# A change to a kernel

A Trainium2 kernel in raw Bass. Each change is traced through the code before it is run; then its result is given, and at the end why.

## The inputs

From the reference program:

~~~python
D_MODEL = 1024
BATCH = 1
SEQ = 512
DEPTH = 2
N_MIXERS = 2
N_CONV = (DEPTH + 1) // 2
N_ATTN = DEPTH // 2
CONV_WIDTH = 31
N_HEADS = 16
HEAD_DIM = D_MODEL // N_HEADS
BLOCK_Q = 128
PEER_HEADS = 8
PEER_DQ = 256
PEER_DQH = PEER_DQ // 2
N_KEYS = 128
N_EXPERTS = N_KEYS * N_KEYS
PEER_TOPK = 16
PEER_CHUNK = 128
ADA_CHUNKS = 6
EPS = 1e-6
kernel_name = 'hybrid_conv_stickbreak_peer_adaln'
_drawn_inputs = setup_inputs
def setup_inputs(seed: int = 0) -> dict:
    key = jax.random.key(seed)
    ks = jax.random.split(key, 24)
    D = D_MODEL
    n = jax.random.normal
    f = jnp.float32
    inv = D ** -0.5
    return {
        'x': n(ks[0], (BATCH, SEQ, D), f),
        'c': n(ks[1], (BATCH, D), f),
        'ada_w': n(ks[2], (DEPTH, D, ADA_CHUNKS * D), f) * (0.5 * inv),
        'ada_b': n(ks[3], (DEPTH, ADA_CHUNKS * D), f) * 0.01,
        'norm_mix_g': 1.0 + 0.02 * n(ks[4], (DEPTH, D), f),
        'norm_ffn_g': 1.0 + 0.02 * n(ks[5], (DEPTH, D), f),
        'cv_w_in': n(ks[6], (N_CONV, D, 2 * D), f) * inv,
        'cv_b_in': n(ks[7], (N_CONV, 2 * D), f) * 0.01,
        'cv_w_dw': n(ks[8], (N_CONV, CONV_WIDTH, D), f) * CONV_WIDTH ** -0.5,
        'cv_b_dw': n(ks[9], (N_CONV, D), f) * 0.01,
        'cv_ln_g': 1.0 + 0.02 * n(ks[10], (N_CONV, D), f),
        'cv_ln_b': n(ks[11], (N_CONV, D), f) * 0.01,
        'cv_w_out': n(ks[12], (N_CONV, D, D), f) * inv,
        'cv_b_out': n(ks[13], (N_CONV, D), f) * 0.01,
        'sb_w_qkv': n(ks[14], (N_ATTN, D, 3 * N_HEADS * HEAD_DIM), f) * inv,
        'sb_w_o': n(ks[15], (N_ATTN, N_HEADS * HEAD_DIM, D), f) * (N_HEADS * HEAD_DIM) ** -0.5,
        'pk_w_q': n(ks[16], (DEPTH, D, PEER_HEADS * PEER_DQ), f) * inv,
        'pk_keys': n(ks[17], (DEPTH, PEER_HEADS, 2, N_KEYS, PEER_DQH), f) * PEER_DQH ** -0.5,
        'pk_u': n(ks[18], (DEPTH, N_EXPERTS, D), f) * inv,
        'pk_v': n(ks[19], (DEPTH, N_EXPERTS, D), f),
        'final_g': 1.0 + 0.02 * n(ks[20], (D,), f),
    }
def setup_inputs(seed=0):
    import zlib
    import numpy as np
    out = dict(_drawn_inputs(seed))
    spreads = {}
    factors = {'norm_mix_g': 2.736,
     'cv_b_in': 4.221,
     'cv_b_dw': 3.205,
     'cv_ln_g': 2.922,
     'cv_ln_b': 4.126,
     'cv_b_out': 3.014,
     'final_g': 2.939}
    for name, (base, spread) in spreads.items():
        noise = np.random.default_rng([zlib.crc32(name.encode()), seed]).standard_normal(out[name].shape)
        drawn = base * np.exp(spread * noise) if base else spread * noise
        out[name] = __import__('jax').numpy.asarray(drawn.astype(out[name].dtype))
    for name, factor in factors.items():
        out[name] = (out[name] * factor).astype(out[name].dtype)
    return out
~~~

## The kernel

This version passes the check below. Parts that the changes do not touch are left out, as marked.

~~~python
from contextlib import ExitStack, contextmanager
import concourse.bass as bass
from concourse import mybir
F32 = mybir.dt.float32
I32 = mybir.dt.int32
U32 = mybir.dt.uint32
ALU = mybir.AluOpType
ACT = mybir.ActivationFunctionType
AX = mybir.AxisListType
P = 128
D = 1024
SEQ = 512
DEPTH = 2
KB = D // P
TILES = SEQ // P
HALF = 2 * P
# ... lines 17 to 20 left out
PH = 8
NK = 128
# ... lines 23 to 26 left out
NC = 256
CHUNK = KB * NC
UR = 8
VR = 4
BATCH = 8
# ... lines 32 to 39 left out
COLS = {}
_at = 0
for _name, _n in (("c", KB), ("g_mix", DEPTH * KB), ("g_ffn", DEPTH * KB), ("b_in", 2 * KB), ("w_dw", KB * WIDTH),
                  ("b_dw", KB), ("ln_g", KB), ("ln_b", KB)):
    COLS[_name] = (_at, _n)
    _at += _n
N_COLS = _at
ADA_CHUNKS = 6 * D // NC
# ... lines 48 to 66 stand in the diff
        self.engine, self.sem, self.met, self.count, self.static = engine, sem, met, 0, 0
    def apart(self):
        self.engine.sem_inc(self.met, 1)
    def __call__(self, instruction):
        instruction.then_inc(self.sem, 1)
        self.count = self.count + 1
        self.static += 1
        self.engine.wait_ge(self.sem, self.count)
    def behind(self, instruction):
        instruction.then_inc(self.sem, 1)
        self.engine.wait_ge(self.sem, self.count)
        self.count = self.count + 1
        self.static += 1
    def free(self, instruction):
        instruction.then_inc(self.sem, 1)
        self.count = self.count + 1
        self.static += 1
    def settle(self):
        self.engine.wait_ge(self.sem, self.count)
# ... lines 86 to 92 left out
        self.count, self.static = base + times * per, static + times * per
assert GROUP * ROUND <= 512 and BATCHES % 2 == 0 and SPARE * QUAD == GROUP and QUAD * ROUND == HALF
def build(nc, a, out):
    with ExitStack() as ctx:
# ... lines 97 to 100 left out
        def sem(name):
            return ctx.enter_context(nc.semaphore(name))
# ... lines 103 to 106 left out
        u_rows = sb("u_rows", [P, UR, D])
        v_rows = sb("v_rows", [P, VR, D])
        weights = sb("weights", [P, 2, CHUNK])
# ... lines 110 to 117 left out
        ada_rows = sb("ada_rows", [P, NC])
        ada_bias = sb("ada_bias", [ADA_CHUNKS, NC])
        ident = sb("ident", [P, P])
        strips = sb("strips", [P, STRIP])
# ... lines 122 to 146 left out
        gate_max = sb("gate_max", [P, 2, 2, PH])
        gate_sum = sb("gate_sum", [P, 2, 2, PH])
        gate_inv = sb("gate_inv", [P, 2, 2, PH])
        xn = scratch[:, 0:D]
        qs = scratch[:, D:2 * D].rearrange("p (s n) -> p s n", s=2)
        y_tmps = scratch[:, 2 * D:3 * D].rearrange("p (c n) -> p c n", c=2)
        y_tmp = scratch[:, 2 * D + 512:3 * D]
        hot2 = scratch[:, 0:2 * GROUP * NK].rearrange("p (s t n) -> p s t n", s=2, t=GROUP)
        hot1 = scratch[:, 2 * GROUP * NK:2 * GROUP * (NK + ROUND)].rearrange("p (s t n) -> p s t n", s=2, t=GROUP)
# ... lines 156 to 163 stand in the diff
        h_w = u_rows[:, 6:8, :].rearrange("p r n -> p (r n)").rearrange("p (k t) -> p k t", k=KB)
        columns_of = [h_t, h_w]
        keys_t = region[:, 0:4096].rearrange("p (k t) -> p k t", k=KB)
# ... lines 167 to 171 left out
        PAST = WIDTH - 1
# ... lines 173 to 180 left out
        rank_room = [[r[:, tt * 1024:(tt + 1) * 1024] for tt in range(2)]
                     for r in (region[:, 10240:12288], u_rows[:, 2:4, :].rearrange("p r n -> p (r n)"))]
        gates_0 = region[:, SPARE * HALF:].rearrange("p (i t) -> p i t", t=HALF)
        gates_1 = region[:, 0:ROUND * HALF].rearrange("p (q i r) -> p q i r", i=ROUND, r=QUAD)
        out_e = [ps(f"out_e{i}") for i in range(4)]
        acc = [ps("acc0"), ps("acc1")]
        mid = [ps("mid0"), ps("mid1")]
        mean, var = out_e[1][:, 0:HALF], out_e[2][:, 0:HALF]
        def col(name, i=None, n=1):
            at, size = COLS[name]
            return cols[:, at:at + size] if i is None else cols[:, i + at:i + at + n]
        cols_in, x_in, b_out_in, g_ffn_in, final_in, keys_in = map(
            sem, ("cols_in", "x_in", "b_out_in", "g_ffn_in", "final_in", "keys_in"))
# ... lines 194 to 201 stand in the diff
                  "rows_ready", "rows_done"))
        root_ready, rstd_ready, xn_ready, xn_t_full, h_t_ready, h_rows_ready = map(
            sem, ("root_ready", "rstd_ready", "xn_ready", "xn_t_full", "h_t_ready", "h_rows_ready"))
        conv_ready, mean_full, centred, squared, var_full, dev_ready, normed, silu_ready = map(
            sem, ("conv_ready", "mean_full", "centred", "squared", "var_full", "dev_ready", "normed", "silu_ready"))
        scores_full, scores_ready = map(sem, ("scores_full", "scores_ready"))
        best_ready, exp_ready, picks_ready = map(sem, ("best_ready", "exp_ready", "picks_ready"))
        z_full, sigs_ready, a_ready, a_t_full, a_t_ready, o_full, o_ready = map(
            sem, ("z_full", "sigs_ready", "a_ready", "a_t_full", "a_t_ready", "o_full", "o_ready"))
        u_in = [sem(f"u_in{i}") for i in range(UR)]
        v_in = [sem(f"v_in{i}") for i in range(VR)]
        u_used, v_used = sem("u_used"), sem("v_used")
        dots_ready, gelu_ready, acts_ready, x_dense, x_gather = map(
            sem, ("dots_ready", "gelu_ready", "acts_ready", "x_dense", "x_gather"))
        utab_in = [sem(f"utab_in{i}") for i in range(2)]
        vtab_in = [sem(f"vtab_in{i}") for i in range(2)]
        picks_t_full, picks_t_ready, hots_ready, gates_full, gates_ready = map(
            sem, ("picks_t_full", "picks_t_ready", "hots_ready", "gates_full", "gates_ready"))
        e_dots_full, e_gelu_ready, e_act_ready, vtab_used, e_out_full = map(
            sem, ("e_dots_full", "e_gelu_ready", "e_act_ready", "vtab_used", "e_out_full"))
        act_steps, dve_steps, pool_steps = sem("act_steps"), sem("dve_steps"), sem("pool_steps")
        pool_waits_met, dve_waits_met = sem("pool_waits_met"), sem("dve_waits_met")
        out_ready, stored = sem("out_ready"), sem("stored")
# ... lines 225 to 233 stand in the diff
            return ((l * 2 + which) * 2 + h) * 2 + tt
        N_NORMS = 4 * 2 * DEPTH
        PK = {(l, h): half_no(l, h) * 8 for l in range(DEPTH) for h in range(2)}
# ... lines 237 to 239 left out
            return (l * ROUNDS + g) * ROUND + i
        @block.sync
        def _(sp):
# ... lines 243 to 257 stand in the diff
                                 ).then_inc(utab_in[s], 16)
                def v_in_(i, s):
# ... lines 260 to 266 stand in the diff
                u_in_(2, 0)
                def pair(i, more):
                    for s in range(2):
                        n = i * 2 + s + dense_no(l, 0)
                        if s == 0 or more:
                            sp.wait_ge(e_dots_full, n)
                            u_in_(i * 2 + (s + 1), 1 - s)
                        sp.wait_ge(vtab_used, n - 1)
                        v_in_(i * 2 + s, s)
# ... lines 276 to 296 stand in the diff
                    tables(0)
                if at == ("qkv", 1, 0, QKV[1]):
                    sp.wait_ge(e_act_ready, NK)
                    sp.dma_start(g_ffn_row, a["g_ffn"][1, :].partition_broadcast(P)).then_inc(g_ffn_in, 16)
                if at == ("qkv", 1, 0, QKV[5]):
                    sp.wait_ge(u_used, 2 * PICKS + U_CREDIT)
                    sp.dma_start(sub_keys, a["keys1"]).then_inc(keys_in, 16)
            tables(1)
            sp.wait_ge(e_act_ready, DEPTH * NK)
            sp.dma_start(final_row, a["final_g"].partition_broadcast(P)).then_inc(final_in, 16)
            for t in range(TILES):
                sp.wait_ge(out_ready, t + 1)
                sp.dma_start(out[t * P:(t + 1) * P, :], x[:, t, :]).then_inc(stored, 16)
            sp.wait_ge(stored, 16 * TILES)
        @block.gpsimd
        def _(pool):
# ... lines 313 to 334 left out
            def u_row(q, b, par, r):
                pool.wait_ge(u_used, (b + q * BATCHES) * BATCH + (r + 1 + U_CREDIT - UR))
# ... lines 337 to 339 left out
            def v_row(q, b, par, r):
                pool.wait_ge(v_used, (b + q * BATCHES) * BATCH + (r + 1 + V_CREDIT - VR))
                steps.apart()
                nc.gpsimd.indirect_dma_start(v_rows[:, r % VR, :], None, a["pk_v"], bass.IndirectOffsetOnAxis(
                    ap=idx_now[:, 1, par, r:r + 1], axis=0)).then_inc(v_in[r % VR], 16)
# ... lines 345 to 357 left out
            for q in range(2 * DEPTH):
                if q % 2 == 0:
                    l = q // 2
                    pool.wait_ge(picks_ready, 4 * l + 4)
                    pool.wait_ge(scores_full, PK[l, 1] + 8)
# ... lines 363 to 371 left out
        def _(pe):
            pe.sem_inc(acc_free, CREDIT)
            pe.sem_inc(scores_ready, CREDIT)
# ... lines 375 to 381 stand in the diff
            def by_token(stage, l, h, i, lhs, bias=None):
                w, to = chunk_in(stage, l, h, i)
                for tt in range(2):
                    if bias is not None:
                        nc.tensor.matmul(to[:, tt * NC:(tt + 1) * NC], ones_row[0:1, :], bias[0:1, i * NC:(i + 1) * NC],
                                         start=True, stop=False)
                    for k in range(KB):
                        last = nc.tensor.matmul(to[:, tt * NC:(tt + 1) * NC], lhs(k, tt), w[:, k * NC:(k + 1) * NC],
                                                start=k == 0 and bias is None, stop=k == KB - 1)
                last.then_inc(acc_full, 1)
            def by_channel(stage, l, h, i):
                w, to = chunk_in(stage, l, h, i)
                for c in range(2):
                    for k in range(KB):
                        last = nc.tensor.matmul(to[:, c * HALF:(c + 1) * HALF], w[:, k * NC + c * P:k * NC + (c + 1) * P],
                                                columns_of[h][:, k, :], start=k == 0, stop=k == KB - 1)
                last.then_inc(acc_full, 1)
# ... lines 399 to 411 left out
            def ada_chunk(n, chunk, to, first):
                window = STRIP - 1 - n
                for k in range(KB):
                    at = k % STRIPS * STRIP
                    last = nc.tensor.matmul(to[at:at + STRIP, 0:NC], c_pad[:, k, window:window + STRIP],
# ... lines 417 to 426 stand in the diff
                                 ).then_inc(ada_full, 1)
            def spread_columns(part, to):
                pe.wait_ge(ada_ready, part + 1)
                pe.wait_ge(strips_ready, 1)
                for c in range(2):
# ... lines 432 to 450 stand in the diff
                    for k in (2 * i, 2 * i + 1):
                        last = nc.tensor.matmul(mean, ones_mean[:, :], c_ts[h][:, k, :], start=k == 0, stop=k == KB - 1)
                if i == KB // 2 - 1:
# ... lines 454 to 466 left out
            def score(l, h, i):
                n = i + PK[l, h]
                pe.wait_ge(acc_free, free("pk", l, h, i))
                pe.wait_ge(scores_ready, n + 1)
                for tt in range(2):
                    for c in range(2):
                        at = tt * 2 * NK + c * NK
                        last = nc.tensor.matmul(mid[i % 2][:, at:at + NK], qs[:, i % 2, c * HALF + tt * P:c * HALF + (tt + 1) * P],
                                                sub_keys[:, i * (2 * NK) + c * NK:i * (2 * NK) + (c + 1) * NK], start=True, stop=True)
                last.then_inc(scores_full, 1)
            def select(l, h, between={}):
                normed_columns(l, h, 1)
# ... lines 479 to 486 stand in the diff
                        between[i]()
                score(l, h, PH - 1)
            def project(h, j, kind):
                if kind < 2:
                    by_channel("qkv", 1, h, kind * 4 + j)
                else:
                    by_token("qkv", 1, h, 8 + j, lambda k, tt: columns_of[h][:, k, tt * P:(tt + 1) * P])
            def first_attention():
                def logits(head):
                    p, e = head // 2, head % 2
                    if head % 4 == 0:
                        pe.wait_ge(acc_free, free("qkv", 1, 0, 4 + head // 4))
                    if head >= 2:
                        pe.wait_ge(sigs_ready, 2 * head - 2)
                    for tt in range(2):
                        n = (tt + 1) * P
                        nc.tensor.matmul(out_e[2 * e][:, tt * P:tt * P + n], q_t[e * HD:(e + 1) * HD, p, tt * P:(tt + 1) * P],
# ... lines 504 to 514 left out
                def head_out(head):
                    p, e = head // 2, head % 2
                    if head % 4 == 0:
                        pe.wait_ge(acc_free, free("qkv", 1, 0, 8 + head // 4))
# ... lines 519 to 536 left out
            def second_attention():
                pe.wait_ge(acc_free, free("qkv", 1, 1, QKV[-1]))
# ... lines 539 to 574 left out
            def peer(l):
                pe.wait_ge(picks_ready, 4 * l + 4)
                pe.wait_ge(mod_ready, 3)
                for m in range(3):
                    for tt in range(2):
                        src = pick_key[:, tt, m, :] if m < 2 else pick_gate[:, 0, tt, :]
                        at = m * HALF + tt * P
# ... lines 582 to 627 left out
                v_block(NK // 2 - 1, 0)
                v_block(NK // 2 - 1, 1)
                for c in range(4):
# ... lines 631 to 642 stand in the diff
            normed_columns(0, 0, 0)
            for i in range(8):
# ... lines 645 to 680 stand in the diff
            norm(1, 0, 1)
            select(1, 0)
            normed_columns(1, 1, 0)
# ... lines 684 to 692 left out
        def _(act):
# ... lines 694 to 697 left out
            def roots(h, t):
                for tt in range(2):
                    steps(nc.scalar.activation(xn[:, :], x[:, t + tt, :], ACT.Square, accum_out=sumsq[:, h, tt:tt + 1]))
                nc.scalar.activation(root[:, h, :], sumsq[:, h, :], ACT.Sqrt, scale=1.0 / D, bias=eps_col[:, :]).then_inc(root_ready, 1)
            def scaled(h, tt):
                nc.scalar.activation(xn[:, :], x[:, 2 * h + tt, :], ACT.Copy, scale=rstd[:, h, tt:tt + 1]).then_inc(xn_ready, 1)
            def squares(l, h, which):
                if which:
                    act.wait_ge(acc_free, free("out", l, h, 3))
                elif l == 0:
                    act.wait_ge(x_in, 16)
# ... lines 709 to 711 left out
            def norm(l, h, which):
                act.wait_ge(mod_ready, 3 if l else 1 + which)
                act.wait_ge(rstd_ready, norm_no(l, h, which, 0) // 2 + 1)
                for tt in range(2):
# ... lines 716 to 719 left out
                    for g in range(2):
                        act.wait_ge(xn_t_full, 2 * n + g + 1)
                        for j in range(4):
                            k = 4 * g + j
                            last = nc.scalar.activation(columns_of[h][:, k, tt * P:(tt + 1) * P], mid[g][:, j * P:(j + 1) * P],
# ... lines 725 to 738 stand in the diff
                                     bias=col("b_in", i)).then_inc(acc_free, 1)
            def square_dev(h):
                for n, blocks in enumerate(quarters):
# ... lines 742 to 746 left out
            def silu(h):
                for k in range(KB):
                    if k % (KB // 2) == 0:
                        act.wait_ge(normed, 2 * h + k // (KB // 2) + 1)
                    last = nc.scalar.activation(c_ts[h][:, k, :], c_ts[h][:, k, :], ACT.Silu, scale=col("ln_g", k), bias=col("ln_b", k))
# ... lines 752 to 758 stand in the diff
                      values[:, 2 * h:2 * h + 2, j * NC:(j + 1) * NC])[kind]
                nc.scalar.activation(to, two, ACT.Copy).then_inc(acc_free, 1)
            def first_attention():
                def sigmoids(head):
                    e = head % 2
                    for tt in range(2):
                        n = (tt + 1) * P
                        act.wait_ge(z_full, 2 * head + 2)
                        for to, sign in ((stay, -1), (beta, 1)):
                            last = nc.scalar.activation(to[:, e, tt, 0:n], out_e[2 * e][:, tt * P:tt * P + n], ACT.Sigmoid,
                                                        scale=sign * HD ** -0.5)
                        last.then_inc(sigs_ready, 1)
                def weights_t(head):
                    e = head % 2
                    for tt in range(2):
                        n = (tt + 1) * P
                        act.wait_ge(a_t_full, 2 * head + 2)
                        nc.scalar.activation(a_t[:, e, 0:tt + 1, tt * P:(tt + 1) * P],
                                             out_e[2 * e + 1][:, tt * P:tt * P + n].rearrange("p (j q) -> p j q", q=P), ACT.Copy
                                             ).then_inc(a_t_ready, 1)
                def head_out(head):
                    p, e = head // 2, head % 2
                    act.wait_ge(o_full, head + 1)
                    nc.scalar.activation(q_t[e * HD:(e + 1) * HD, p:p + 1, :],
                                         mid[e][e * HD:(e + 1) * HD, 0:HALF].unsqueeze(1), ACT.Copy).then_inc(o_ready, 1)
# ... lines 784 to 793 left out
            def second_attention():
                def sigmoids(head, e):
                    for tt in range(2):
                        n = (2 + tt + 1) * P
                        act.wait_ge(z_full, (head + HEADS) * 2 + (tt + 1))
                        for to, sign in ((stay, -1), (beta, 1)):
                            last = nc.scalar.activation(to[:, e, tt, 0:n], out_e[2 * e + tt][:, 0:n], ACT.Sigmoid, scale=sign * HD ** -0.5)
                        last.then_inc(sigs_ready, 1)
                def head_out(head, p, e, more):
                    if more:
                        sigmoids(head + 1, 1 - e)
                    for tt in range(2):
                        n = (2 + tt + 1) * P
                        act.wait_ge(a_t_full, (head + HEADS) * 2 + (tt + 1))
                        nc.scalar.activation(a_t[:, e, 0:n // P, tt * P:(tt + 1) * P],
                                             acc[tt][:, 0:n].rearrange("p (j q) -> p j q", q=P), ACT.Copy).then_inc(a_t_ready, 1)
                    act.wait_ge(o_full, head + (HEADS + 1))
                    nc.scalar.activation(q_t[e * HD:(e + 1) * HD, bass.ds(p, 1), :],
                                         mid[e][e * HD:(e + 1) * HD, 0:HALF].unsqueeze(1), ACT.Copy).then_inc(o_ready, 1)
                sigmoids(0, 0)
                with act.Fori(0, PAIRS - 1) as p:
                    for e in range(2):
                        head_out(p * 2 + e, p, e, True)
                for e in range(2):
# ... lines 818 to 824 stand in the diff
                                     mid[i % 2][:, :].rearrange("p (t n) -> p t n", t=2), ACT.Copy).then_inc(scores_ready, 1)
            def select(l, h, between={}):
                for i in range(PH):
# ... lines 828 to 832 left out
                take_scores(l, h, PH - 1)
# ... lines 834 to 838 left out
            def row_gelu(q, b):
                act.wait_ge(dots_ready, b + (q * BATCHES + 1))
                at = bass.ds(b * BATCH, BATCH)
                nc.scalar.activation(acts[:, at], dots[:, at], ACT.Gelu).then_inc(gelu_ready, 1)
            def peer(l):
                act.wait_ge(picks_t_full, l + 1)
                nc.scalar.activation(pick_t[:, 0:2, :].rearrange("p m t -> p (m t)"), mid[0][:, :], ACT.Copy)
                nc.scalar.activation(pick_t[:, 2, :], mid[1][:, 0:HALF], ACT.Copy).then_inc(picks_t_ready, 1)
# ... lines 847 to 861 left out
                for g in range(ROUNDS):
                    q = 2 * l + g
                    def blocks(b):
                        for n in range(PER_BATCH):
                            act.wait_ge(e_dots_full, b * PER_BATCH + (dense_no(l, g) + n + 1))
                            nc.scalar.activation(e_act[:, n % 2, :], acc[n % 2][:, 0:HALF], ACT.Gelu).then_inc(e_gelu_ready, 1)
# ... lines 868 to 875 left out
            def ada(part):
                act.wait_ge(ada_full, part + 1)
                nc.scalar.activation(ada_rows[:, :], out_e[part % 2][:, 0:NC], ACT.Copy).then_inc(ada_ready, 1)
            squares(0, 0, 0)
            squares(0, 1, 0)
            ada(0)
            norm(0, 0, 0)
            glu(0, 0)
            glu(0, 1)
            norm(0, 1, 0)
            for i in range(2, 8):
                glu(0, i)
# ... lines 888 to 906 stand in the diff
            norm(1, 0, 0)
# ... lines 908 to 914 stand in the diff
            norm(1, 0, 1)
            select(1, 0)
            for j in range(4):
# ... lines 918 to 937 left out
        def _(dve):
# ... lines 939 to 946 left out
            def spread_columns(part):
                dve.wait_ge(cols_full, part + 1)
                columns = mid[part % 2][:, 0:2 * ADA_CHUNKS].rearrange("p (c m k) -> p m k c", c=2, m=6)
                norms = ((0, 0, "g_mix"), (2, 3, "g_ffn"))[part:part + 1] or ((0, 0, "g_mix"), (2, 3, "g_ffn"))
                for to, m, _ in norms:
                    for r in range(2):
                        steps(nc.vector.tensor_copy(mod_cols[:, to + r, :].rearrange("p (k c) -> p k c", c=2), columns[:, m + r]))
                for to, _, g in norms:
                    last = stt_op(out=mod_cols[:, to + 1, :], in0=mod_cols[:, to + 1, :], scalar=1.0,
                                  in1=col(g, part // 2 * KB, KB), op0=ALU.add, op1=ALU.mult)
                last.then_inc(mod_ready, 1)
            def scale_row(l):
                dve.wait_ge(rows_ready, 8 * (l + 1))
# ... lines 960 to 962 left out
            def gather_rows(l, tt):
                dve.wait_ge(xn_ready, norm_no(l, 1, 1, tt) + 1)
# ... lines 965 to 971 stand in the diff
                steps(tt_op(both, acc[m % 2][:, :].rearrange("p (t n) -> p t n", t=2),
                            g1_row[:, at].unsqueeze(1).to_broadcast([P, 2, NC]), ALU.mult))
                to = x[:, 2 * h:2 * h + 2, at]
                tt_op(to, to, both, ALU.add).then_inc(acc_free, 1)
                dve.wait_ge(acc_free, free("out", l, h, i))
            def conv(h, i, taps):
                if taps[0] == 0:
                    for k in (2 * i, 2 * i + 1):
                        dve.wait_ge(acc_free, free("glu", 0, h, k))
                    now = u_t[:, 2 * i:2 * i + 2, PAST + h * HALF:PAST + (h + 1) * HALF]
                    steps(tt_op(now, now, c_ts[h][:, 2 * i:2 * i + 2, :], ALU.mult))
                for j in taps:
                    for k in (2 * i, 2 * i + 1):
                        to = c_ts[h][:, k, :]
                        seen = u_t[:, k, h * HALF + j:h * HALF + j + HALF]
                        tap = col("w_dw", k * WIDTH + j)
                        if j == 0:
                            steps.behind(ts_op(to, seen, tap, col("b_dw", k), ALU.mult, ALU.add))
# ... lines 990 to 1025 left out
            def rank(l, h, head):
# ... lines 1027 to 1041 left out
                def list_(tt, c):
                    at = head * (2 * NK) + c * NK
                    return scores[h][:, tt, at:at + NK]
                dve.wait_ge(scores_ready, PK[l, h] + head + 1 + CREDIT)
# ... lines 1046 to 1098 left out
            def weigh(q, b):
                dve.wait_ge(gelu_ready, b + (q * BATCHES + 1))
                at = bass.ds(b * BATCH, BATCH)
                tt_op(acts[:, at], acts[:, at], pick_gate[:, 1, q % 2, at], ALU.mult).then_inc(acts_ready, 1)
                dve.wait_ge(acts_ready, b + (q * BATCHES + 1))
            def v_add(q, b, r):
                n = (b + q * BATCHES) * BATCH + r
                dve.wait_ge(v_in[r % VR], (b + q * BATCHES) * (16 * BATCH // VR) + 16 * (r // VR + 1))
# ... lines 1107 to 1109 left out
            def add_gather(g, c):
                half = slice(c * 512, (c + 1) * 512)
                steps(tt_op(y_tmp[:, :], y[:, half], g2_row[:, half], ALU.mult))
                steps(tt_op(x[:, 2 + g, half], x[:, 2 + g, half], y_tmp[:, :], ALU.add))
            def peer(l):
                dve.wait_ge(picks_t_ready, l + 1)
                def hots(g, i, s):
# ... lines 1117 to 1123 left out
                    tt_op(hot2[:, s, :, :], iota_keys[:, :].unsqueeze(1).to_broadcast(full),
                          pick_t[:, 1, tokens].unsqueeze(2).to_broadcast(full), ALU.is_equal).then_inc(hots_ready, 1)
# ... lines 1126 to 1133 left out
                for g in range(ROUNDS):
                    q = 2 * l + g
                    steps(nc.vector.memset(y[:, :], 0.0))
                    dve.wait_ge(gates_ready, (l * ROUNDS + g + 1) * GROUPS + CREDIT)
# ... lines 1138 to 1160 left out
                    dve.wait_ge(gates_ready, (l + 1) * ROUNDS * GROUPS + CREDIT)
                    if g == ROUNDS - 1:
                        dve.wait_ge(e_out_full, l + 1)
                        for tt in range(2):
                            for c in range(2):
                                steps.behind(tt_op(y_tmps[:, c, :], out_e[2 * tt + c][:, :], g2_row[:, c * 512:(c + 1) * 512], ALU.mult))
                            for c in range(2):
                                half = slice(c * 512, (c + 1) * 512)
# ... lines 1169 to 1294 left out
~~~

## The check

Each version is built for the chip and then run in the instruction-level simulator with its race detector on. The run must end, and the outputs must be finite and agree with the reference within bounds. A version can fail by a data race, a semaphore race, a deadlock, NaN or inf, wrong values, a read of memory that it has not written, or a refusal by the build. The simulator fills memory that was never written with NaN and refuses most reads of bytes that still belong to an earlier tile.

## Change 1, to the kernel above

~~~diff
--- before.py
+++ after.py
@@ -48,19 +48,16 @@
 STRIP = 32
 STRIPS = P // STRIP
 NOW = 8
-ASIDE = NOW - 2
 QKV = [kind * 4 + j for j in range(4) for kind in range(3)]
-def beside(stage, half, count, first):
-    return [c for i in range(count) for c in ((stage, 0, half, i), ("ada", 1, 0, first + i))]
-CHAIN = ([("ada", 0, 0, 0), ("ada", 0, 0, 1)] +
-         [c for i in range(8) for c in (("glu", 0, 0, i), ("ada", 0, 0, NOW + 2 * i), ("ada", 0, 0, NOW + 2 * i + 1))] +
-         [("glu", 0, 1, i) for i in range(8)] +
-         beside("out", 0, 4, 0) + beside("pk", 0, 8, 4) + beside("out", 1, 4, 12) + beside("pk", 1, 8, 16) +
-         [(*c[:2], h, i) for h in range(2) for c, k in ((("qkv", 1), QKV), (("out", 1), range(4)), (("pk", 1), range(8)))
-          for i in k])
+CHAIN = ([("glu", 0, h, i) for h in range(2) for i in range(8)] +
+         [(c, 0, h, i) for h in range(2) for c, k in (("out", 4), ("pk", 8)) for i in range(k)] +
+         [(c, 1, h, i) for h in range(2) for c, k in (("qkv", QKV), ("out", range(4)), ("pk", range(8))) for i in k])
 NUMBER = {_c: _n for _n, _c in enumerate(CHAIN)}
-IN_ACC = {_c: _n for _n, _c in enumerate(_c for _c in CHAIN if _c[0] != "ada")}
-OF_ADA = {_c: _n for _n, _c in enumerate(_c for _c in CHAIN if _c[0] == "ada")}
+BESIDE = ({("glu", 0, 0, _i): [(0, NOW + 2 * _i), (0, NOW + 2 * _i + 1)] for _i in range(8)} |
+          {("glu", 0, 1, _i): [(1, _i)] for _i in range(8)} | {("out", 0, 0, _i): [(1, 8 + _i)] for _i in range(4)} |
+          {("pk", 0, 0, _i): [(1, 12 + _i)] for _i in range(8)} | {("out", 0, 1, _i): [(1, 20 + _i)] for _i in range(4)})
+ADA = [_a for _c in CHAIN for _a in BESIDE.get(_c, ())]
+OF_ADA = {_a: _n for _n, _a in enumerate(ADA)}
 SH1, SC1, G1, SH2, SC2, G2 = range(0, ADA_CHUNKS, D // NC)
 class Steps:
     def __init__(self, engine, sem, met):
@@ -156,8 +153,9 @@
         y = mod_rows[:, 0:D]
         pick_t = mod_rows[:, D:D + 3 * HALF].rearrange("p (m t) -> p m t", m=3)
         e_act = mod_rows[:, 2 * D:2 * D + 2 * HALF].rearrange("p (s t) -> p s t", s=2)
-        aside = ([u_rows[:, i:i + 2, :].rearrange("p r n -> p (r n)") for i in range(0, UR, 2)] +
-                 [v_rows[:, i:i + 2, :].rearrange("p r n -> p (r n)") for i in range(0, VR, 2)])[:ASIDE]
+        ada_slots = [v_rows[:, i:i + 2, :].rearrange("p r n -> p (r n)") for i in range(0, VR, 2)]
+        now = ([weights[:, i, :] for i in range(2)] +
+               [u_rows[:, i:i + 2, :].rearrange("p r n -> p (r n)") for i in range(0, UR, 2)] + ada_slots)
         sub_keys = u_rows[:, 0:2, :].rearrange("p r n -> p (r n)")
         scores = [u_rows[:, 2:6, :].rearrange("p r n -> p (r n)").rearrange("p (t n) -> p t n", t=2),
                   v_rows[:, 0:4, :].rearrange("p r n -> p (r n)").rearrange("p (t n) -> p t n", t=2)]
@@ -194,8 +192,9 @@
         consts_ready = sem("consts_ready")
         weights_in = [sem(f"weights_in{i}") for i in range(2)]
         bias_in = sem("bias_in")
-        aside_in = [sem(f"aside_in{i}") for i in range(ASIDE)]
-        aside_used = sem("aside_used")
+        now_in = [sem(f"now_in{i}") for i in range(NOW)]
+        now_used = sem("now_used")
+        ada_in = [sem(f"ada_in{i}") for i in range(2)]
         acc_full, acc_free, ada_used = sem("acc_full"), sem("acc_free"), sem("ada_used")
         c_silu_ready, c_pad_ready, strips_ready, ada_full, ada_ready, cols_full, rows_full, mod_ready, rows_ready, rows_done = map(
             sem, ("c_silu_ready", "c_pad_ready", "strips_ready", "ada_full", "ada_ready", "cols_full", "rows_full", "mod_ready",
@@ -225,9 +224,9 @@
         CREDIT = 2
         U_CREDIT, V_CREDIT = BATCH, BATCH
         def full(stage, l, h, i):
-            return IN_ACC[stage, l, h, i] + 1
+            return NUMBER[stage, l, h, i] + 1
         def free(stage, l, h, i):
-            return CREDIT + IN_ACC[stage, l, h, i] + 1
+            return CREDIT + NUMBER[stage, l, h, i] + 1
         def half_no(l, h):
             return 2 * l + h
         def norm_no(l, h, which, tt):
@@ -243,15 +242,19 @@
             sp.dma_start(cols[:, :], a["cols"]).then_inc(cols_in, 16)
             src = {("ada", 0): a["ada0"], ("ada", 1): a["ada1"], ("glu", 0): a["w_in"], ("out", 0): a["w_out"],
                    ("pk", 0): a["pk0"], ("qkv", 1): a["w_qkv"], ("out", 1): a["w_o"], ("pk", 1): a["pk1"]}
-            def consumed(n):
-                sp.wait_ge(*((ada_used, OF_ADA[CHAIN[n]] + 1) if CHAIN[n][0] == "ada" else (acc_full, IN_ACC[CHAIN[n]] + 1)))
             def load(n):
                 stage, l, h, i = CHAIN[n]
                 if (stage, l, h) == ("qkv", 1, 0) and i in QKV[:2]:
                     sp.wait_ge(vtab_used, l * NK - 1 + n % 2)
                 elif n >= 2:
-                    consumed(n - 2)
+                    sp.wait_ge(acc_full, n - 1)
+                else:
+                    sp.wait_ge(now_used, n + 1)
                 sp.dma_start(weights[:, n % 2, :], src[stage, l][i, :, :]).then_inc(weights_in[n % 2], 16)
+            def load_ada(l, i):
+                n = OF_ADA[l, i]
+                sp.wait_ge(*((ada_used, n - 1) if n >= 2 else (now_used, NOW)))
+                sp.dma_start(ada_slots[n % 2], src["ada", l][i, :, :]).then_inc(ada_in[n % 2], 16)
             def tables(l):
                 def u_in_(i, s):
                     sp.dma_start(weights[:, s, 0:D], a["u_t"][bass.ds(i + l * NK, 1), :, :].rearrange("a p n -> p (a n)")
@@ -260,7 +263,7 @@
                     sp.dma_start(weights[:, s, D:2 * D], a["pk_v"][bass.ds((i + l * NK) * NK, NK), :]).then_inc(vtab_in[s], 16)
                 ahead = NUMBER["qkv", 1, 0, 0] if l == 0 else len(CHAIN)
                 for s in range(2):
-                    consumed(ahead - 2 + (ahead + s) % 2)
+                    sp.wait_ge(acc_full, ahead - 1 + (ahead + s) % 2)
                     u_in_(s, s)
                     v_in_(s, s)
                 sp.wait_ge(e_dots_full, dense_no(l, 0) + 1)
@@ -276,21 +279,22 @@
                 with sp.Fori(1, NK // 2 - 1) as i:
                     pair(i, True)
                 pair(NK // 2 - 1, False)
+            for i in range(NOW):
+                sp.dma_start(now[i], a["ada0"][i, :, :]).then_inc(now_in[i], 16)
+                if i == 1:
+                    sp.dma_start(ada_bias[:, :], a["ada_b"][0, :].rearrange("(i n) -> i n", n=NC)).then_inc(bias_in, 16)
+                if i == 4:
+                    sp.dma_start(x[:, :, :], a["x"].rearrange("(t p) d -> p t d", p=P)).then_inc(x_in, 16)
             for n in range(len(CHAIN)):
                 load(n)
                 at = CHAIN[n]
-                if at == ("ada", 0, 0, 1):
-                    sp.dma_start(ada_bias[:, :], a["ada_b"][0, :].rearrange("(i n) -> i n", n=NC)).then_inc(bias_in, 16)
-                    sp.dma_start(aside[0], a["ada0"][2, :, :]).then_inc(aside_in[0], 16)
-                    sp.dma_start(x[:, :, :], a["x"].rearrange("(t p) d -> p t d", p=P)).then_inc(x_in, 16)
-                    for i in range(1, ASIDE):
-                        sp.dma_start(aside[i], a["ada0"][2 + i, :, :]).then_inc(aside_in[i], 16)
+                for l, i in BESIDE.get(at, ()):
+                    load_ada(l, i)
+                if at == ("glu", 0, 0, 1):
+                    sp.dma_start(sub_keys, a["keys0"]).then_inc(keys_in, 16)
                     sp.dma_start(b_out_row, a["b_out"].rearrange("(o n) -> o n", o=1)).then_inc(b_out_in, 16)
                     sp.dma_start(g_ffn_row, a["g_ffn"][0, :].partition_broadcast(P)).then_inc(g_ffn_in, 16)
-                if at == ("glu", 0, 0, 1):
-                    sp.wait_ge(aside_used, 1)
-                    sp.dma_start(sub_keys, a["keys0"]).then_inc(keys_in, 16)
-                if at == ("ada", 1, 0, 1):
+                if at == ("glu", 0, 1, 1):
                     sp.wait_ge(ada_full, 2)
                     sp.dma_start(ada_bias[:, :], a["ada_b"][1, :].rearrange("(i n) -> i n", n=NC)).then_inc(bias_in, 16)
                 if at == CHAIN[NUMBER["qkv", 1, 0, QKV[0]] - 1]:
@@ -375,7 +379,7 @@
             pe.sem_inc(gates_ready, CREDIT)
             pe.wait_ge(consts_ready, 1)
             def chunk_in(stage, l, h, i):
-                n, m = NUMBER[stage, l, h, i], IN_ACC[stage, l, h, i]
+                n, m = NUMBER[stage, l, h, i], NUMBER[stage, l, h, i]
                 pe.wait_ge(weights_in[n % 2], 16 * (n // 2 + 1))
                 pe.wait_ge(acc_free, m + 1)
                 return weights[:, n % 2, :], acc[m % 2]
@@ -417,10 +421,11 @@
                                             chunk[:, k * NC:(k + 1) * NC], start=first and k < STRIPS, stop=False,
                                             tile_position=(0, at))
                 return last
-            def ada(l, n, to, first=False):
-                at = NUMBER["ada", l, 0, n]
-                pe.wait_ge(weights_in[at % 2], 16 * (at // 2 + 1))
-                ada_chunk(n, weights[:, at % 2, :], to, first).then_inc(ada_used, 1)
+            def beside(stage, l, h, i):
+                for layer, n in BESIDE.get((stage, l, h, i), ()):
+                    at = OF_ADA[layer, n]
+                    pe.wait_ge(ada_in[at % 2], 16 * (at // 2 + 1))
+                    ada_chunk(n, ada_slots[at % 2], out_e[1 - layer], n == (0 if layer else NOW)).then_inc(ada_used, 1)
             def ada_bias_in(part, to):
                 pe.wait_ge(bias_in, 32 if part == 2 else 16)
                 nc.tensor.matmul(to[:, 0:NC], ident[0:ADA_CHUNKS, :], ada_bias[:, :], start=False, stop=True
@@ -432,19 +437,18 @@
                     last = nc.tensor.matmul(to[:, c * ADA_CHUNKS:(c + 1) * ADA_CHUNKS], ada_rows[:, c * P:(c + 1) * P],
                                             strips[:, 0:ADA_CHUNKS], start=True, stop=True)
                 last.then_inc(cols_full, 1)
-            def spread_rows(l):
-                if l:
+            def spread_rows(l, halves, banks):
+                if l and halves[0] == 0:
                     pe.wait_ge(x_dense, l)
                     pe.wait_ge(x_gather, l)
-                for m, first in enumerate((G1, SH2, SC2, G2)):
-                    for c in range(D // NC):
-                        if m >= 2 and c % 2 == 0:
-                            pe.wait_ge(rows_ready, 8 * l + 2 * (m - 2) + c // 2 + 1)
-                        pick = strips[:, first + c:first + c + 1].to_broadcast([P, P])
-                        last = nc.tensor.matmul(out_e[2 * (m % 2) + c // 2][:, c % 2 * NC:(c % 2 + 1) * NC], pick, ada_rows[:, :],
-                                                start=True, stop=True)
-                        if c % 2:
-                            last.then_inc(rows_full, 1)
+                for i in halves:
+                    if i >= len(banks):
+                        pe.wait_ge(rows_ready, 8 * l + i - len(banks) + 1)
+                    for c in range(2):
+                        row = (G1, SH2, SC2, G2)[i // 2] + i % 2 * 2 + c
+                        last = nc.tensor.matmul(banks[i % len(banks)][:, c * NC:(c + 1) * NC],
+                                                strips[:, row:row + 1].to_broadcast([P, P]), ada_rows[:, :], start=True, stop=True)
+                    last.then_inc(rows_full, 1)
             def means(h, pairs):
                 for i in pairs:
                     pe.wait_ge(conv_ready, h * (KB // 2) + i + 1)
@@ -479,8 +483,7 @@
                 pe.wait_ge(keys_in, 16 * (l + 1))
                 for i in range(PH):
                     by_channel("pk", l, h, i)
-                    if l == 0:
-                        ada(1, (16 if h else 4) + i, out_e[0])
+                    beside("pk", l, h, i)
                     if i:
                         score(l, h, i - 1)
                     if i in between:
@@ -631,12 +634,9 @@
                     last = nc.tensor.matmul(out_e[c][:, :], zero_row[0:1, :], zero_row[0:1, 0:1].to_broadcast([1, 512]), start=False, stop=True)
                 last.then_inc(e_out_full, 1)
             pe.wait_ge(c_pad_ready, 1)
-            for n in range(2):
-                ada(0, n, out_e[0], n == 0)
-            for i in range(ASIDE):
-                pe.wait_ge(aside_in[i], 16)
-                last = ada_chunk(2 + i, aside[i], out_e[0], False)
-            last.then_inc(aside_used, 1)
+            for i in range(NOW):
+                pe.wait_ge(now_in[i], 16)
+                ada_chunk(i, now[i], out_e[0], i == 0).then_inc(now_used, 1)
             ada_bias_in(0, out_e[0])
             spread_columns(0, mid[0])
             norm(0, 0, 0)
@@ -645,36 +645,37 @@
                 if i == 4:
                     norm(0, 1, 0)
                 by_channel("glu", 0, 0, i)
-                for n in range(NOW + 2 * i, NOW + 2 * i + 2):
-                    ada(0, n, out_e[1], n == NOW)
+                beside("glu", 0, 0, i)
             ada_bias_in(1, out_e[1])
             normed_columns(0, 1, 0)
             for i in range(8):
                 by_channel("glu", 0, 1, i)
+                beside("glu", 0, 1, i)
                 if i == 1:
                     spread_columns(1, mid[1])
-                    spread_rows(0)
+                if 2 <= i < 6:
+                    spread_rows(0, (2 * i - 4, 2 * i - 3), out_e[2:4])
             pe.wait_ge(rows_ready, 8)
             means(0, range(4))
             variance(0)
             for i in range(4):
                 conv_out(0, i)
-                ada(1, i, out_e[0], i == 0)
+                beside("out", 0, 0, i)
             norm(0, 0, 1)
             select(0, 0, {1: lambda: means(1, range(4)), 3: lambda: variance(1)})
             for i in range(4):
                 conv_out(1, i)
-                ada(1, 12 + i, out_e[0])
+                beside("out", 0, 1, i)
+            ada_bias_in(2, out_e[0])
             norm(0, 1, 1)
             select(0, 1)
-            ada_bias_in(2, out_e[0])
             spread_columns(2, mid[0])
             peer(0)
             norm(1, 0, 0)
             normed_columns(1, 0, 0)
             for kind in range(3):
                 project(0, 0, kind)
-            spread_rows(1)
+            spread_rows(1, range(8), out_e)
             norm(1, 1, 0)
             first_attention()
             attention_out(0)
@@ -725,14 +726,14 @@
                                                         ACT.Identity, scale=mod_cols[:, 2 * which + 1, k:k + 1],
                                                         bias=mod_cols[:, 2 * which, k:k + 1])
                     last.then_inc(h_t_ready, 1)
-            def spread_rows(l):
+            def spread_rows(l, halves, banks):
                 rows = [g1_row, sh2_row, sc2_row, g2_row]
-                for i in range(8):
+                for i in halves:
                     act.wait_ge(rows_full, 8 * l + i + 1)
-                    nc.scalar.activation(rows[i // 2][:, i % 2 * 512:(i % 2 + 1) * 512], out_e[i % 4][:, :], ACT.Copy
+                    nc.scalar.activation(rows[i // 2][:, i % 2 * 512:(i % 2 + 1) * 512], banks[i % len(banks)][:, :], ACT.Copy
                                          ).then_inc(rows_ready, 1)
             def glu(h, i):
-                m = IN_ACC["glu", 0, h, i]
+                m = NUMBER["glu", 0, h, i]
                 act.wait_ge(acc_full, full("glu", 0, h, i))
                 nc.scalar.activation(c_ts[h][:, i, :], acc[m % 2][:, HALF:2 * HALF], ACT.Sigmoid, bias=col("b_in", KB + i))
                 nc.scalar.activation(u_t[:, i, PAST + h * HALF:PAST + (h + 1) * HALF], acc[m % 2][:, 0:HALF], ACT.Identity,
@@ -752,7 +753,7 @@
                 last.then_inc(silu_ready, 1)
             def take(h, j, kind):
                 i = kind * 4 + j
-                m = IN_ACC["qkv", 1, h, i]
+                m = NUMBER["qkv", 1, h, i]
                 act.wait_ge(acc_full, full("qkv", 1, h, i))
                 two = acc[m % 2][:, :].rearrange("p (c t) -> p c t", c=2)
                 to = (q_t[:, 2 * j:2 * j + 2, :], keys_t[:, 2 * j:2 * j + 2, h * HALF:(h + 1) * HALF],
@@ -818,7 +819,7 @@
                     head_out(HEADS - 2 + e, PAIRS - 1, e, e == 0)
             def take_q(l, h, i):
                 act.wait_ge(acc_full, full("pk", l, h, i))
-                nc.scalar.activation(qs[:, i % 2, :], acc[IN_ACC["pk", l, h, i] % 2][:, :], ACT.Copy).then_inc(acc_free, 1)
+                nc.scalar.activation(qs[:, i % 2, :], acc[NUMBER["pk", l, h, i] % 2][:, :], ACT.Copy).then_inc(acc_free, 1)
             def take_scores(l, h, i):
                 act.wait_ge(scores_full, PK[l, h] + i + 1)
                 nc.scalar.activation(scores[h][:, :, i * (2 * NK):(i + 1) * (2 * NK)],
@@ -888,19 +889,19 @@
             ada(1)
             for i in range(8):
                 glu(1, i)
-                if i == 1:
-                    spread_rows(0)
+                if 2 <= i < 6:
+                    spread_rows(0, (2 * i - 4, 2 * i - 3), out_e[2:4])
             square_dev(0)
             deviation(0)
             silu(0)
             squares(0, 0, 1)
             norm(0, 0, 1)
             select(0, 0, {1: lambda: square_dev(1), 3: lambda: deviation(1), 6: lambda: silu(1)})
+            ada(2)
             squares(0, 1, 1)
             norm(0, 1, 1)
             select(0, 1)
             exps(0, 0)
-            ada(2)
             exps(0, 1)
             peer(0)
             squares(1, 0, 0)
@@ -908,7 +909,7 @@
             for kind in range(3):
                 take(0, 0, kind)
             squares(1, 1, 0)
-            spread_rows(1)
+            spread_rows(1, range(8), out_e)
             norm(1, 1, 0)
             first_attention()
             squares(1, 0, 1)
@@ -965,7 +966,7 @@
                 steps(tt_op(h_rows[:, tt, :], xn[:, :], sc2_row, ALU.mult))
                 tt_op(h_rows[:, tt, :], h_rows[:, tt, :], sh2_row, ALU.add).then_inc(h_rows_ready, 1)
             def residual(l, h, i):
-                m = IN_ACC["out", l, h, i]
+                m = NUMBER["out", l, h, i]
                 dve.wait_ge(acc_full, full("out", l, h, i))
                 at = slice(i * NC, (i + 1) * NC)
                 both = y_tmp[:, :].rearrange("p (t n) -> p t n", t=2)
~~~

### Trace

1. Hunks in order.
- CHAIN loses its ada entries. NUMBER now numbers acc chunks, and BESIDE, ADA and OF_ADA place the ada chunks.
- `aside` becomes `now` (two `weights` slots, four u_rows pairs, two v_rows pairs) and `ada_slots` (v_rows pairs).
- New semaphores are now_in, now_used and ada_in. full/free use NUMBER.
- SP gets new waits in load, load_ada and tables, a new opening sequence, and keys0 without the aside_used wait.
- PE gets beside(), and spread_rows takes halves and banks. ada_bias_in(2) moves before norm(0,1,1).
- ACT gets the matching spread_rows, and ada(2) moves from after exps(0,0) to before squares(0,1,1).
- DVE residual and the ACT takes use NUMBER for the acc parity.

2. Numbering. The order is glu 0..15, out(0,0) 16..19, pk(0,0) 20..27, out(0,1) 28..31, pk(0,1) 32..39, qkv from 40, total 88. This is the old chain without ada, so NUMBER equals the old IN_ACC. BESIDE holds 16+8+4+8+4 = 40 entries: layer 0 chunks 8..23 and layer 1 chunks 0..23, each once. The count agrees with 8+40 = 48.

3. Is a weights slot overwritten early? load(0) waits now_used 1 and load(1) waits 2, and `now[0]` and `now[1]` are those slots. load(n) waits acc_full n-1, the increment of chunk n-2. tables(0): ahead=40, so s=0 waits 39 (chunk 38, slot 0) and s=1 waits 40 (chunk 39, slot 1). For qkv, n=40 waits vtab_used 127 and n=41 waits 128; blocks 126 and 127 are the last users of those slots. Closed.

4. Can keys0 land in u_rows[0:2] while PE reads now[2]? SP has already run load_ada(0,8), whose n=0 wait is `now_used, NOW`, i.e. 8. PE reads of all eight slots are complete there. That line replaces aside_used.

5. ada slots. Chunk n goes to slot n%2 and waits ada_used n-1, the use of n-2. First trip: n=0 and 1 wait now_used 8. n=2 waits ada_used 1, given after glu(0,0,0). Middle: n=17 waits 16, given by chunk 15 beside glu(0,0,7). Last: n=39 waits 38. PE waits ada_in[1] at 16*20 = 320, the twentieth load of that slot. Each load waits for the previous user on its slot, so increments of one semaphore do not mix. scores[1] covers v_rows, but ACT writes it only after scores_full of half 1, later on PE than every beside; matmuls complete in order. Definitions such as c_ts lie in left-out lines, so overlap there is not judged.

6. Bias. The second load waits ada_full 2, after both first readers. SP meets it at glu(0,1,1), with glu(0,1,0) and earlier already loaded, so PE can reach ada_bias_in(1). Part 2 waits 32. No cycle.

7. Banks. Layer 1 starts accumulating in out_e[0] beside glu(0,1,0). ACT's copy of part 0 out of it was awaited by `pe.wait_ge(ada_ready, part + 1)` in spread_columns(0). Rows use out_e[2:4], mean is out_e[1] and var is out_e[2]. variance(0) comes after rows_ready 8, and means(0) after ada_ready 2. Nothing printed touches out_e[0] meanwhile.

8. spread_rows(0): glu step 2 issues halves 0,1; step 3 issues 2,3, with half 2 waiting rows_ready 1; step 5 issues 6,7, with half 7 waiting rows_ready 6. Bank i%2 was last read by half i-2, which is what i-1 counts. ACT interleaves identically, so it neither stalls nor misreads. For l=1, banks=out_e gives the old bank i%4, the old wait i-3 and the same row numbers.

9. ada_rows is one buffer. ACT ada(2) overwrites it after ada_full 3. PE gives that after all spread_rows(0) matmuls, in issue order. PE reaches it through conv_out(1), whose scores and silu(1) ACT issued inside select(0,0) before ada(2). Neither a race nor a deadlock.

10. What else did ada(2)'s old place order? PE runs `select(0, 1)` and then `spread_columns(2, mid[0])`, whose waits are ada_ready 3 and strips_ready 1. Formerly ACT issued ada(2) after its whole select(0,1), so ada_ready 3 implied that every take_scores copy from mid[0] and mid[1] had finished. Now ada_ready 3 arrives before norm(0,1,1), long before.

11. Does another wait cover mid[0]? Head 6 of half 1 scores into `mid[i % 2]` = mid[0]; head 7 uses mid[1]. score(0,1,7) waits scores_ready PK+8. With CREDIT 2 that means PK+6 copies, i.e. heads 0..5 of this half, and the copy of head 6 is not included. It also waits acc_free for pk(0,1,7), i.e. take_q(7). The ACT loop body is in left-out lines. PE's order by_channel(i) then score(i-1), together with a separate scores_ready wait, fits take_q(i) before take_scores(i-1), under which take_q(7) precedes the copy of head 6. Were the order reversed, acc_free would cover it; no printed line shows this.

12. Under the fitting order, PE finishes score(7) and at once writes mid[0][:, 0:48] in spread_columns(2). ACT may only then be in `nc.scalar.activation(scores[h]..., mid[i % 2]...)` for head 6. PE's write and ACT's read hit one bank and the same columns, with no semaphore between them. The Trainium skill's PSUM page says such a pair on one bank and quadrant raises a collision and is not arbitrated. take_scores(7) reads mid[1] and is untouched.

13. Weighing. Numbering, slot reuse, row halves and the bias reload close by printed waits. The open fault is the write of mid[0] by spread_columns(2), whose ordering came from the late ada(2). It depends on the left-out ACT loop order, which is very likely the unfavourable one. A detector should be expected to report an unordered PSUM access before any wrong value shows.

Verdict before the run: it fails with a data race (chance of passing: 14 in 100).

### Result

The version failed with a data race.

~~~text
PsumBankConflict: PSUM bank conflict (core 0): Activation READ(mid0) and the earlier PE WRITE(mid0) both use PSUM bank 6, partitions 0-31, and nothing orders them: the earlier instruction is PE instruction #1225 and engine Activation is only synchronized with PE instructions through #1219.
Prior Instruction I-3783 :  PE Matmult out=[dt.float32@mid0_set+24:[[512, 128], [1, 24]]] in=[dt.float32@strips_set:[[32, 128], [1, 24]], dt.float32@ada_rows_set+128:[[256, 128], [1, 128]]] start_tensor_calc=True stop_tensor_calc=True tile_size=(128, 128) tile_position=(0, 0)  update:S[cols_full]++1
Current Instruction I-6240 : ACT Activation wait:S[scores_full]>=15 out=[dt.float32@v_rows_set+1536:[[4096, 128], [2048, 2], [1, 256]]] in=[dt.float32@mid0_set:[[512, 128], [1, 512]], 0, 1, 0] func=ActivationFunctionType.Copy  update:S[scores_ready]++1
~~~

## Trying a fix

Step 12 found it: `scores_full>=15` is PK[0, 1] + 6 + 1, head 6's copy on Activation, against PE #1225 of `spread_columns(2, mid[0])`. PE needs that copy's own count, 8 + 7 + CREDIT = 17; a wait there keeps the early `ada(2)`.

~~~diff
--- before.py
+++ after.py
@@ -670,4 +670,5 @@
             norm(0, 1, 1)
             select(0, 1)
+            pe.wait_ge(scores_ready, PK[0, 1] + PH - 1 + CREDIT)
             spread_columns(2, mid[0])
             peer(0)
~~~

The count 17 is reached only when Activation's copy of head 6 completes, so the write of `mid[0]` follows its last reader. Head 7 reads `mid[1]`, and its increment comes after the counted ones on the same engine. No printed line makes that copy wait on the columns, so a deadlock is unlikely. The remaining risk is a second fault in left-out lines, such as an overlap of `ada_slots` with another buffer. Chance of passing: 84 in 100.

The patched version passed the check.

The pass confirms that no reported conflict remains once PE waits for head 6's copy; the patched version was not run on a chip. The patch cures the fault: the wait orders the bank's reader before its writer, and 17 leaves head 7's copy free to overlap the column spread. It gives up only the overlap of that spread with head 6's copy; `ada(2)` stays early. The change's other hunks were not run singly.

## Why change 1 failed

The rule is the PSUM page's in the Trainium skill: a PE write and an ACT read on one bank and quadrant must be ordered.

Before the change, the late `ada(2)` stood behind ACT's `select(0, 1)`, so `pe.wait_ge(ada_ready, part + 1)` implied every score copy. The chip does not arbitrate; an overlap raises an error and can corrupt the scores, so a run on a chip can go wrong too (not run).

The trace in hindsight. Steps 10 to 12 decided it, and they hold: the order lost with the late `ada(2)`, the count of copies that head 7's wait covers, and the pair on mid[0]. Step 11 inferred from PE's printed order, for the left-out lines of ACT's `select`, that `take_q` for head 7 precedes the copy of head 6; the message settles that `acc_free` did not order the pair. Step 5 left the placement of c_ts unjudged, and the patched version shows no fault there in the simulator.

To carry over. When a producer on another engine is issued earlier, list everything its semaphore implied by its old queue position, and recount any credited wait that is left to guard a reused PSUM bank.
